# A change to a kernel

A Trainium2 kernel in Tile. Each change is traced through the code before it is run; then its result is given, and at the end why.

## The inputs

From the reference program:

~~~python
D_MODEL = 1024
BATCH = 1
SEQ = 512
DEPTH = 2
GRID_W = 64
CTX_LEN = 256
HEAD_DIM = 64
GROUP_WIDTH = D_MODEL // 4
MIX_WIDTH = 4 * GROUP_WIDTH
S5_WIDTH = GROUP_WIDTH
S5_CH = 16
S5_GROUPS = S5_WIDTH // S5_CH
S5_STATE = 64
NA_HEADS = GROUP_WIDTH // HEAD_DIM
NA_KR = 8
NA_KC = 16
GQA_Q_HEADS = GROUP_WIDTH // HEAD_DIM
GQA_KV_HEADS = max(GQA_Q_HEADS // 2, 1)
GQA_GROUP = GQA_Q_HEADS // GQA_KV_HEADS
GQA_BLOCK = 128
LRU_WIDTH = GROUP_WIDTH
LRU_BLOCKS = GROUP_WIDTH // HEAD_DIM
LRU_BLOCK_DIM = LRU_WIDTH // LRU_BLOCKS
LRU_CONV = 4
LRU_C = 8.0
D_FF = ((8 * D_MODEL // 3 + 127) // 128) * 128
FFN_RES = 0.5
ROPE_BASE = 10000.0
EPS = 1e-6
N_MOD = 9
IN_SPLITS = (S5_WIDTH,
             NA_HEADS * HEAD_DIM, NA_HEADS * HEAD_DIM, NA_HEADS * HEAD_DIM,
             GQA_Q_HEADS * HEAD_DIM, GQA_KV_HEADS * HEAD_DIM, GQA_KV_HEADS * HEAD_DIM,
             LRU_WIDTH, LRU_WIDTH)
IN_COLS = sum(IN_SPLITS)
~~~

The reference program's inputs, by name, type and shape:

~~~text
x: float32 [1, 512, 1024]
c: float32 [1, 1024]
ctx: float32 [1, 256, 1024]
c_ctx: float32 [1024]
w_ada: float32 [2, 1024, 9216]
b_ada: float32 [2, 9216]
g_ffn1: float32 [2, 1024]
w_ffn1_in: float32 [2, 1024, 5632]
w_ffn1_out: float32 [2, 2816, 1024]
g_mix: float32 [2, 1024]
w_in: float32 [2, 1024, 2048]
w_out: float32 [2, 1024, 1024]
s5_lambda_re: float32 [2, 2, 16, 64]
s5_lambda_im: float32 [2, 2, 16, 64]
s5_log_step: float32 [2, 2, 16]
s5_b_re: float32 [2, 2, 16, 64, 16]
s5_b_im: float32 [2, 2, 16, 64, 16]
s5_c_re: float32 [2, 2, 16, 16, 64]
s5_c_im: float32 [2, 2, 16, 16, 64]
s5_d: float32 [2, 256]
s5_w_glu: float32 [2, 256, 256]
na_rpb: float32 [2, 4, 15, 31]
gqa_q_norm: float32 [2, 64]
gqa_k_norm: float32 [2, 64]
lru_conv_w: float32 [2, 4, 256]
lru_conv_b: float32 [2, 256]
lru_w_a: float32 [2, 2, 4, 64, 64]
lru_b_a: float32 [2, 2, 256]
lru_w_x: float32 [2, 2, 4, 64, 64]
lru_b_x: float32 [2, 2, 256]
lru_lambda: float32 [2, 2, 256]
g_ffn2: float32 [2, 1024]
w_ffn2_in: float32 [2, 1024, 5632]
w_ffn2_out: float32 [2, 2816, 1024]
g_final: float32 [1024]
~~~

## The kernel

This version passes the check below. Parts that the changes do not touch are left out, as marked.

~~~python
import math
from contextlib import ExitStack, contextmanager
import numpy as np
import concourse.bass as bass
import concourse.tile as tile
from concourse import mybir
from concourse._compat import with_exitstack
F32 = mybir.dt.float32
F32R = mybir.dt.float32r
AF = mybir.ActivationFunctionType
ALU = mybir.AluOpType
P = 128
D = 1024
NT = D // P
TL = 512
TC = 256
TT = TL + TC
DFF = 2816
NFF = DFF // P
# ... lines 20 to 33 stand in the diff
    def __init__(self, ctx, tc, A, out):
        self.tc, self.nc, self.A, self.out = tc, tc.nc, A, out
        self.ctx = ctx
        ent = ctx.enter_context
        self.const = ent(tc.tile_pool(name="const", bufs=1))
        self.small = ent(tc.tile_pool(name="small", bufs=4))
        self.wraw = ent(tc.tile_pool(name="wraw", bufs=5))
        self.wb = ent(tc.tile_pool(name="wb", bufs=4))
        self.psb = ent(tc.tile_pool(name="psb", bufs=2, space=bass.MemoryType.PSUM))
        self.psm = ent(tc.tile_pool(name="psm", bufs=2, space=bass.MemoryType.PSUM))
        self.dram = ent(tc.tile_pool(name="dram", bufs=1, space=bass.MemoryType.DRAM))
        self.pool = ent(tc.tile_pool(name="p", bufs=1))
        self.uid = 0
        self.held = {}
        self.zs = self.xs = None
        self.room(Z_SLOTS, 0)
    def t(self, tag, dt=F32):
        if tag == "z" and self.zs is None:
            tag = "l"
        if tag in SLOTS:
            return self.pool.tile([P, W], dt, name=self.nm(tag), tag=tag, bufs=SLOTS[tag])
        return {"z": self.zs, "x": self.xs}[tag].tile([P, W], dt, name=self.nm(tag), tag=tag)
    def room(self, z, x):
        for name, n in (("xs", x), ("zs", z)):
            held = self.held.pop(name, None)
            if held:
                held.__exit__(None, None, None)
            setattr(self, name, None)
        for name, n in (("xs", x), ("zs", z)):
            if n:
                self.held[name] = self.tc.tile_pool(name=self.nm(name), bufs=n, reuse_waits="tile")
                setattr(self, name, self.held[name].__enter__())
    def bank(self, name, tag="psm"):
        return self.psm.tile([P, 512], F32, name=self.nm(name), tag=tag)
    def nm(self, s):
        self.uid += 1
        return f"{s}_{self.uid}"
    def setup(self):
        nc, c = self.nc, self.const
        self.ident = c.tile([P, P], F32, name="ident")
        nc.gpsimd.dma_start(self.ident, self.A["k_ident"])
        self.ones = c.tile([P, 1], F32, name="ones")
# ... lines 76 to 78 left out
        self.R = c.tile([P, TT], F32, name="R")
# ... lines 80 to 93 left out
        raws = [[], []]
# ... lines 95 to 106 left out
    def setup_rest(self):
# ... lines 108 to 117 left out
        for t, s in ((self.perm, "k_perm"), (self.bones, "k_bones")):
            nc.sync.dma_start(t, self.A[s])
    def load_rpb(self):
# ... lines 121 to 123 left out
        z = self.const.tile([1, 64], F32, name="zrow")
# ... lines 125 to 127 left out
        nc.sync.dma_start(self.rpb[64:64 + m].unsqueeze(0), self.A["na_rpb"].rearrange("l h a b -> (l h a b)").unsqueeze(0))
# ... lines 129 to 131 left out
    def load_vectors(self, l, names=None):
        nc, A = self.nc, self.A
        pk = self.small.tile([P, TT], F32, name=self.nm("pack"), tag="sq", bufs=2)[:, :P]
        if l < 2:
            q = nc.scalar if l == 0 and names == self.FIRST else nc.sync
            r0 = n = 0 if names == self.FIRST else self.row0[self.ROWS[2][0]]
            for name, r in names:
                src = A[name][l]
# ... lines 140 to 143 left out
            if names == self.REST:
                for i, name in enumerate(("gqa_q_norm", "gqa_k_norm")):
                    for hh in range(2):
                        q.dma_start(pk[n - r0 + i:n - r0 + i + 1, hh * 64:hh * 64 + 64], A[name][l][None, :])
                n += 2
        else:
            r0, n = 0, 24
            nc.scalar.dma_start(pk[0:8, :], A["c"][0].rearrange("(a p) -> a p", p=P))
            nc.scalar.dma_start(pk[8:16, :], A["c_ctx"].rearrange("(a p) -> a p", p=P))
            nc.scalar.dma_start(pk[16:24, :], A["g_final"].rearrange("(a p) -> a p", p=P))
        ps = self.bank("pv", "pst")
# ... lines 155 to 163 stand in the diff
    def load_rows(self, t, b):
        raw = self.t("g")
        src = self.A["x"][0, t * P:(t + 1) * P, :] if t < 4 else self.A["ctx"][0, (t - 4) * P:(t - 3) * P, :]
        self.nc.sync.dma_start(raw[:, :512], src[:, b * 512:(b + 1) * 512])
        return raw
    def transpose_rows(self, raws):
        nc = self.nc
        self.h = []
        for j in range(NT):
            ps = self.psb.tile([P, 1024], F32, name=self.nm("px"), tag="psb")
            for t in range(6):
                o = (j % 4) * P
                nc.tensor.transpose(ps[:, t * P:(t + 1) * P], raws[j // 4][t][:, o:o + P], self.ident)
            h = self.t("e")
            (nc.vector.tensor_copy if j % 2 else nc.scalar.copy)(h[:, :TT], ps[:, :TT])
            self.h.append(h)
            self.sq_tile(j, TT, nc.vector)
    def park(self):
        self.hd = self.dram.tile([NT, P, TT], F32, name=self.nm("hd"))
        for j in range(NT):
# ... lines 184 to 187 left out
    def ada_first(self, q0, groups, tags):
        nc = self.nc
        st, kg = {}, groups // 2
        def rows(k0, part=None):
            src = self.A["w_ada"][0, :, q0 * 512:q0 * 512 + 1024].rearrange("(k p) c -> p k c", p=P)
            for k in range(k0, k0 + 2) if part != 1 else ():
                for q in range(2):
                    st[k, q] = self.t(tags[2 * k + q])[:, :512]
                    nc.sync.dma_start(st[k, q], src[:, k, q * 512:(q + 1) * 512])
            if part == 0:
                return
            if k0 == 0:
                st["ps"] = self.bank("pa")
            ps = st["ps"]
            for k in range(k0, k0 + 2):
                for q in range(2):
                    o = 32 * (q * kg + k % kg)
                    nc.tensor.matmul(ps[o:o + 2, :], lhsT=self.s2[:, k, :], rhs=st[k, q], start=(k < kg), stop=(k >= NT - kg))
            if k0 + 2 == NT:
                done()
        def done():
            ps, arow = st["ps"], self.t("z")[:, :512]
            nc.vector.memset(arow, 0.0)
            for q in range(groups):
                nc.scalar.copy(arow[32 * q:32 * q + 2, :], ps[32 * q:32 * q + 2, :])
            pt = self.bank("pt", "pst")
            for b in range(4):
                nc.tensor.transpose(pt[:, b * P:(b + 1) * P], arow[:, b * P:(b + 1) * P], self.ident)
            src = pt.rearrange("p (b q g r) -> p g q b r", b=4, g=kg, q=4 // kg)[:, :, :2, :, 0:2]
            self.ada_add(0, 4 * q0, [src[:, g] for g in range(kg)])
        return [lambda part=None, k=k: rows(k, part) for k in range(0, NT, 2)]
    def ada_add(self, l, c, parts):
        n = parts[0].shape[1] * parts[0].shape[2]
        out = self.mods[l][:, c:c + n, :].rearrange("p (q b) r -> p q b r", b=parts[0].shape[2])
        bias = self.col(l, "b_ada", c, n).rearrange("p (q b) -> p q b", b=parts[0].shape[2]).unsqueeze(3).to_broadcast(list(out.shape))
        for i, x in enumerate(parts):
# ... lines 224 to 254 stand in the diff
        g = self.col(l, gname, 0, 8).unsqueeze(2).to_broadcast([P, NT, 2])
        self.nc.vector.scalar_tensor_tensor(gs, self.mods[l][:, 8 * mi:8 * mi + 8, :], 1.0, g, ALU.add, ALU.mult)
        return gs
    def gate(self, l, mi, f):
        gt = self.small.tile([P, NT, 2], F32, name=self.nm("gt"), tag="gt", bufs=2)
        self.nc.vector.tensor_scalar_mul(gt, self.mods[l][:, 8 * mi:8 * mi + 8, :], f)
        return gt
    def segs(self, nt):
        return ((0, TL, 0),) if nt == TL else ((0, TL, 0), (TL, TT, 1))
    def hg_shift(self, j, l, mi):
        h, lo = self.hg[j]
        sh = self.mods[l][:, 8 * mi + j, :]
        self.nc.scalar.copy(h[:, 0:2], sh)
        self.nc.vector.tensor_sub(lo[:, 0:2], sh, h[:, 0:2].bitcast(F32))
    def hg_tile(self, j, l, mi, gs, nt):
        nc = self.nc
        if j == 0:
            self.hg, self.sx = [], None
        h, lo = self.t("g", F32R), self.t("g", F32R)
        self.hg.append((h, lo))
        if mi is not None:
            self.hg_shift(j, l, mi)
        for a, b, i in self.segs(nt):
            nc.scalar.activation(h[:, 2 + a:2 + b], self.h[j][:, a:b], AF.Copy, scale=gs[:, j, i:i + 1])
            nc.vector.scalar_tensor_tensor(lo[:, 2 + a:2 + b], self.h[j][:, a:b], gs[:, j, i:i + 1],
                                           h[:, 2 + a:2 + b].bitcast(F32), ALU.mult, ALU.subtract)
        if mi is not None:
            self.sq_tile(j, nt)
    def sq_tile(self, j, nt, eng=None):
# ... lines 284 to 286 left out
        else:
            sq = self.small.tile([P, TT], F32, name=self.nm("sq"), tag="sq", bufs=2)
            nc.scalar.square(sq[:, :nt], self.h[j][:, :nt])
            (eng or nc.gpsimd).tensor_add(self.ssq[:, :nt], self.ssq[:, :nt], sq[:, :nt])
    def exp_small(self, pool, out, x):
        V, sh = self.nc.vector, list(out.shape)
        k, r, p = (pool.tile(sh, F32, name=self.nm(t), tag=t + str(sh[1]), bufs=1) for t in ("ex_k", "ex_r", "ex_p"))
        i = pool.tile(sh, mybir.dt.int32, name=self.nm("ex_i"), tag="ex_i" + str(sh[1]), bufs=1)
        V.tensor_scalar(r, x, -104.0, 89.0, ALU.max, ALU.min)
        V.tensor_scalar(k, r, LOG2E, ROUND, ALU.mult, ALU.add)
        V.tensor_scalar_add(k, k, -ROUND)
        V.tensor_scalar_max(k, k, -127.0)
        for c in (LN2_1, LN2_2):
            V.scalar_tensor_tensor(r, k, -c, r, ALU.mult, ALU.add)
        V.tensor_scalar(p, r, 1.0 / 5040, 1.0 / 720, ALU.mult, ALU.add)
# ... lines 302 to 304 left out
        V.tensor_scalar(i, k, 127.0, 8388608.0, ALU.add, ALU.mult)
        V.tensor_mul(out, p, i.bitcast(F32))
    def rsqrt(self, r, src, scale):
        V, sh = self.nc.vector, list(r.shape)
        v, t = (self.small.tile([P, int(np.prod(sh[1:]))], F32, name=self.nm(x), tag=x + str(len(sh)), bufs=2) for x in ("rs_v", "rs_t"))
# ... lines 310 to 312 left out
        V.tensor_scalar(v, src, scale, EPS, ALU.mult, ALU.add)
        V.tensor_scalar(t.bitcast(I32), v.bitcast(I32), 1, None, ALU.logical_shift_right)
        V.tensor_scalar(r.bitcast(I32), t.bitcast(I32), -1.0, 1597463007.0, ALU.mult, ALU.add)
        for _ in range(3):
            V.scalar_tensor_tensor(t, r, -0.5, r, ALU.mult, ALU.mult)
            V.tensor_mul(t, t, v)
            V.scalar_tensor_tensor(r, t, 1.5, r, ALU.add, ALU.mult)
    def rms_factor(self, nt):
        nc = self.nc
        n = nt // P
        ps = self.bank("pr", "pst")
        for i in range(n):
            nc.tensor.matmul(ps[:, i:i + 1], lhsT=self.ssq[:, i * P:(i + 1) * P], rhs=self.ones, start=True, stop=True)
        r = self.small.tile([P, 8], F32, name=self.nm("r6"), tag="r6")
        self.rsqrt(r[:, :n], ps[:, :n], 1.0 / D)
        for b in range(0, n, 4):
            m = min(4, n - b)
            pb = self.bank("pb", "pst")
            for i in range(m):
# ... lines 332 to 362 stand in the diff
        for k in range(kn):
            xh, xl = xs(k)
            for i, (wt, xt) in enumerate(((hi, xl), (lo, xh), (hi, xh))):
                for dst, (a, b) in chunks:
                    nc.tensor.matmul(dst, lhsT=wt[k], rhs=xt[:, a:b], start=(k == 0 and i == 0),
                                     stop=(k == kn - 1 and i == 2))
    def hgx(self, k):
        return self.hg[k]
# ... lines 371 to 375 left out
    def in_tile(self, w, nt):
        ps = self.psb.tile([P, 1024], F32, name=self.nm("pi"), tag="psb")
        self.mm(self.in_chunks(ps, nt), w, self.hgx, NT)
        return ps
    def in_chunks(self, ps, nt):
        o, m = self.at(nt), nt // 2 + 2
        return (ps[:, o - 2:512], (0, m)), (ps[:, 512:o + nt], (m, nt + 2))
    def in_pair(self, wa, wb, nt, late):
        ps = [self.psb.tile([P, 1024], F32, name=self.nm("pi"), tag="psb") for _ in range(2)]
        for i in (1, 0):
            for p, w in zip(ps, (wa, wb)):
                self.mm(self.in_chunks(p, nt)[i:i + 1], w, self.hgx, NT)
# ... lines 388 to 420 stand in the diff
            tb = self.t("z")
            nc.vector.tensor_copy(bc, pa[:, t0 - 2:t0])
            nc.vector.tensor_mul(ta[:, :nt], pa[:, t0:t0 + nt], self.R[:, :nt])
            for a, b, i in self.segs(nt):
                nc.scalar.activation(ta[:, a:b], ta[:, a:b], AF.Silu, bias=bc[:, i:i + 1])
            for a, b, p in parts:
                nc.vector.tensor_mul(tb[:, a:b], p, self.R[:, a:b])
            for a, b, i in self.segs(nt):
                nc.vector.scalar_tensor_tensor(tb[:, a:b], tb[:, a:b], pb[:, t0 - 2 + i:t0 - 1 + i], ta[:, a:b], ALU.add, ALU.mult)
# ... lines 430 to 436 stand in the diff
                if f == f0 + fn - 1:
# ... lines 438 to 444 stand in the diff
                self.last_group(w_out, f0, fn, raw, u, gate)
                continue
            for j in range(NT):
                if j and j % 2 == 0:
                    raw = self.wload(w_out, f0, fn, j * P)
                w = self.wsplit(raw, fn, (j % 2) * P)
                ps = self.psb.tile([P, 1024], F32, name=self.nm("po"), tag="psb")
                self.mm(self.halves(ps, nt) if nt > TL else ((ps[:, :nt], (0, nt)),), w, lambda k: u[f0 + k], fn)
                self.residual(j, ps, gate, nt)
                if last:
                    finish(j)
            f0 += fn
        for hs in hooks:
            for hk in hs:
                hk()
    def u_parts(self, tb, nt):
        uh = self.t("l", F32R)
        ul = self.t("l", F32R)
        self.nc.scalar.copy(uh[:, :nt], tb)
        self.nc.gpsimd.tensor_sub(ul[:, :nt], tb, uh[:, :nt].bitcast(F32))
        return uh, ul
    LO = W // 2
    def st_tile(self, kk, l, mi, gs, nt):
        nc = self.nc
        if kk == 0:
            self.sx = []
        m, w = nt // 2, nt // 2 + 2
        X = [self.t(self.xtag.pop(0), F32R) for _ in range(7)]
        hi = [x[:, :w] for x in X]
        lo = [x[:, self.LO:self.LO + w] for x in X]
        b11, b12, b21, b22 = (x[:, o:o + w] for x in (self.t("l"), self.t("l" if kk == 3 else "e")) for o in (0, self.LO))
        for j, d0, d1 in ((2 * kk, b11, b12), (2 * kk + 1, b21, b22)):
            nc.gpsimd.tensor_copy(d0[:, 0:2], self.mods[l][:, 8 * mi + j, :])
            nc.gpsimd.memset(d1[:, m:w], 0.0)
            for a, b, i in self.segs(nt):
                for dst, c0, c1 in ((d0[:, 2:w], 0, m), (d1, m, nt)):
                    p, q = max(a, c0), min(b, c1)
                    if p < q:
                        nc.scalar.activation(dst[:, p - c0:q - c0], self.h[j][:, p:q], AF.Copy, scale=gs[:, j, i:i + 1])
        def two(i, x):
            nc.scalar.copy(hi[i], x)
            nc.vector.tensor_sub(lo[i], x, hi[i].bitcast(F32))
        E = nc.vector if kk == 3 else nc.gpsimd
        two(0, b11)
        two(1, b21)
        E.tensor_sub(b11, b12, b11)
        E.tensor_sub(b12, b22, b12)
        two(5, b22)
        E.tensor_sub(b22, b22, b11)
        two(2, b22)
        two(3, b11)
        two(4, b12)
# ... lines 497 to 537 stand in the diff
        V.tensor_add(c11, product(1, w), c21)
        V.tensor_add(c21, product(2, w), c21)
        V.tensor_add(c12, product(3, m), c21[:, :m])
        p = product(4, w)
# ... lines 542 to 554 stand in the diff
    def residual(self, j, ps, gate, nt):
        o = self.at(nt) if nt > TL else 0
        for a, b, i in self.segs(nt):
            self.nc.vector.scalar_tensor_tensor(self.h[j][:, a:b], ps[:, o + a:o + b], gate[:, j, i:i + 1], self.h[j][:, a:b],
                                                ALU.mult, ALU.add)
    def last_group(self, w_out, f0, fn, raw, u, gate):
        self.tok = [[self.t("g")[:, :512] for _ in range(2)] for _ in range(4)]
        ws = []
        H = TL // 2
        for j in range(NT):
            if j and j % 2 == 0:
                raw = self.wload(w_out, f0, fn, j * P)
            ws.append(self.split_kept(raw, fn, j))
        for hf in range(2):
            c = slice(hf * H, hf * H + H)
            for j in range(NT):
                ps = self.bank("po")[:, :H] if j % 2 else self.psb.tile([P, 1024], F32, name=self.nm("po"), tag="psb")[:, :H]
                self.mm(((ps, (c.start, c.stop)),), ws[j], lambda k: u[f0 + k], fn)
                h = self.h[j][:, c]
                self.nc.vector.scalar_tensor_tensor(h, ps, gate[:, j, 0:1], h, ALU.mult, ALU.add)
                self.final_tile(j, hf, c)
                if hf and j == SUMS_AT:
                    self.sums(0, slice(0, H))
                if hf and j == FINAL_AT:
                    self.final(0)
        self.final(1)
# ... lines 581 to 593 stand in the diff
        sq = self.ssq[:, c]
        if j:
            sq = self.small.tile([P, TT], F32, name=self.nm("sq"), tag="sq", bufs=2)[:, c]
        nc.scalar.square(sq, self.h[j][:, c])
        if j and not (end and hf):
            nc.gpsimd.tensor_add(self.ssq[:, c], self.ssq[:, c], sq)
        self.sq = sq
        hs, g = self.t("z")[:, c], self.cols[2][:, 16 + j:17 + j]
        end = end and hf
        if end:
# ... lines 604 to 606 left out
        if end:
            self.sums(hf, c)
        ps = self.bank("pf", "pst")
        for i in range(2):
            nc.tensor.transpose(ps[:, i * P:(i + 1) * P], hs[:, i * P:(i + 1) * P], self.ident)
        for i in range(2):
            (nc.scalar.copy if i or end or not hf else nc.vector.tensor_copy)(self.tok[2 * hf + i][j // 4][:, j % 4 * P:j % 4 * P + P],
                                                                    ps[:, i * P:(i + 1) * P])
    def sums(self, hf, c):
        nc = self.nc
        ps = self.bank("pr", "psm")
        for i in range(2):
            for k, t in enumerate((self.ssq[:, c], self.sq)[:hf + 1]):
                nc.tensor.matmul(ps[:, i:i + 1], lhsT=t[:, i * P:(i + 1) * P], rhs=self.ones, start=(k == 0), stop=(k == hf))
        self.r = self.small.tile([P, 8], F32, name=self.nm("r6"), tag="r6")
# ... lines 622 to 632 left out
LOG2PI = 1.0 / (2.0 * math.pi)
PI_1 = 6.28125
PI_2 = 0.0019340515136718750
PI_3 = 2.0 * math.pi - PI_1 - PI_2
NC5 = 95
AHEAD = 2000
# ... lines 639 to 644 left out
class Mixer:
    def __init__(self, net, l, need_ctx):
        self.n, self.l, self.need_ctx = net, l, need_ctx
        self.nc, self.tc, self.A = net.nc, net.tc, net.A
        self.ntq = TT if need_ctx else TL
        self.Y = [None] * NT
        self.out = {}
        self.parts = {}
    def t(self, tag, dt=F32, w=TT):
        return self.n.t(tag, dt)[:, :w]
    def psb(self, name):
        return self.n.psb.tile([P, 1024], F32, name=self.n.nm(name), tag="psb")
    def small_t(self, w, tag, bufs=6):
        return self.n.small.tile([P, w], F32, name=self.n.nm(tag), tag=tag, bufs=bufs)
    def unit_t(self, tag, bufs=3):
        return self.X.tile([P, TT], F32, name=self.n.nm(tag), tag=tag, bufs=bufs)
    def run(self, w_in, w_out, gate, finish):
        n, nt = self.n, self.ntq
        self.w_in = w_in
# ... lines 664 to 682 stand in the diff
            self.held.__exit__(None, None, None)
        if name:
            self.held = self.tc.tile_pool(name=self.n.nm(name), bufs=1, reuse_waits="tile")
            self.X = self.held.__enter__()
    TILES = ((0, 1, "e", 0), (1, 1, "e", 0), (12, 1, "e", 0), (13, 1, "e", 0), (8, 0, "e", 0), (9, 0, "e", 0),
             (10, 1, "e", 0), (11, 1, "e", 0), (14, 0, "e", 0), (15, 0, "e", 0), (2, 0, "l", -1), (3, 0, "l", -1),
             (4, 1, "l", 1), (5, 1, "l", 1), (6, 1, "l", 1), (7, 1, "l", 1))
    def beside(self):
        self.scratch("x5")
        lru, s5 = self.lru(), self.s5()
        self.units = self.attention()
        step = lambda g, k=1: lambda: [next(g) for _ in range(k)]
        side = {1: [self.s5_in], 2: [step(lru), step(s5)], 3: [step(s5), step(lru)], 4: [step(s5), step(lru, 2)],
                5: [step(s5), step(lru)], 6: [step(s5), step(lru, 2)], 7: [step(s5), step(lru), self.gqa_norm],
                8: [step(s5), self.gqa_scale], 9: [step(s5), self.gqa_turn], 10: [step(s5), self.lru_gate],
                11: [lambda: self.scratch("pp"), step(self.units, FIRST_UNITS)]}
        for i in range(12, 15):
            side[i] = [step(self.units, UNITS[self.l])]
        return side
    def evac(self, ps, nt, tag, way):
        n, nc = self.n, self.nc
        with self.tc.high_priority(offset=AHEAD):
            bc = n.small.tile([P, 2], F32, name=n.nm("bc"), tag="bc")
# ... lines 706 to 708 left out
            if way:
                rows = lambda v: v[:, :TL].rearrange("p (r c) -> p r c", r=8)
                nc.vector.tensor_mul(by_columns(out[:, :TL], way), rows(ps[:, o:o + TL]), rows(n.R))
                if nt > TL:
                    nc.vector.tensor_mul(out[:, TL:nt], ps[:, o + TL:o + nt], n.R[:, TL:nt])
            else:
                nc.vector.tensor_mul(out[:, :nt], ps[:, o:o + nt], n.R[:, :nt])
# ... lines 716 to 718 left out
    def split(self, src, nt, tag="l", slow=False):
        nc = self.nc
        hi, lo = self.t("l", F32R), self.t(tag, F32R)
# ... lines 722 to 727 left out
    def lru(self):
        n, nc, l, A = self.n, self.nc, self.l, self.A
        col = n.col
        wl = []
        for gi, w in enumerate((A["lru_w_a"], A["lru_w_x"])):
# ... lines 733 to 743 left out
        for gi, bn in enumerate(("lru_b_a", "lru_b_x")):
            nc.vector.tensor_scalar_mul(hb[:, 4 * gi:4 * gi + 4], col(l, bn, 0, 4), 0.5)
        self.hl = []
        for ct in range(2):
# ... lines 748 to 755 left out
            st = []
# ... lines 757 to 777 left out
            for dr, (r, i, a, s) in enumerate(st):
                nc.gpsimd.tensor_mul(i, i, r)
                z = (lambda v: v) if dr == 0 else rev
                last = s[:, TT - 1:TT] if dr == 0 else s[:, TL:TL + 1]
# ... lines 782 to 790 left out
        nc, nt = self.nc, self.ntq
# ... lines 792 to 817 left out
        self.nc.tensor.matmul(dst, lhsT=q, rhs=kl[:, a:b], start=True, stop=False)
        self.nc.tensor.matmul(dst, lhsT=q, rhs=kh[:, a:b], start=False, stop=True)
    def softmax(self, p, s, acc, bias=None, r=-1.0):
# ... lines 821 to 824 left out
        nc.vector.tensor_tensor_reduce(p, s, bias, r, 3.0e38, ALU.add, ALU.min, accum_out=mx)
# ... lines 826 to 828 left out
        ps = n.bank("pt", "pst")
# ... lines 830 to 834 left out
        todo, at = [], {}
# ... lines 836 to 853 left out
    def group(self, units, done):
        st = {}
        out = []
        m = len(units)
        for u, (score, blocks, vs) in enumerate(units):
            def first(u=u, score=score):
# ... lines 860 to 862 left out
            def second(u=u, blocks=blocks):
                p = st[u]
                pt = self.unit_t("PT", 4)
# ... lines 866 to 888 left out
        ps = n.bank("py", "pst")
# ... lines 890 to 894 left out
    def ctx_units(self, qs, ks, vs, y, r=lambda qi, hh: -1.0):
# ... lines 896 to 900 left out
                ps = self.psb("pc")
# ... lines 902 to 907 left out
    def gqa_norm(self):
# ... lines 909 to 915 left out
        for i, (src, m) in enumerate(zip(self.gts, self.nts)):
            sq = self.t("l")
# ... lines 918 to 925 left out
        for src, m in zip(self.gts[:2], self.nts):
# ... lines 927 to 934 left out
    def gqa_scale(self):
        n, nc = self.n, self.nc
        src = self.gts[2]
        for a, b, _ in n.segs(TT):
            pb = n.bank("pb", "pst")
# ... lines 940 to 947 left out
        for src in self.gts:
# ... lines 949 to 954 left out
    def stack_q(self, src, nt, scale=1.0, tag="g"):
# ... lines 956 to 964 left out
    def stack_k(self, src, hh, tag="g"):
# ... lines 966 to 984 left out
        n, nc, nt = self.n, self.nc, self.ntq
# ... lines 986 to 998 left out
                ps = self.psb("ps")
# ... lines 1000 to 1012 left out
    def na_gather(self, head):
        nc, d = self.nc, self.n.rpb
        g = self.t("e")
        rows = g[:, :384].rearrange("(c r) x -> r c x", r=8)
# ... lines 1017 to 1020 left out
    def na_bias(self, gs, v):
        G = self.nc.gpsimd
# ... lines 1023 to 1030 left out
        n, nc, nt = self.n, self.nc, self.ntq
# ... lines 1032 to 1056 left out
                ps = self.psb("ps")[:, :512]
# ... lines 1058 to 1085 left out
    def s5(self):
        n, nc, co, X = self.n, self.nc, self.n.s5c[self.l], self.X
        V, G = nc.vector, nc.gpsimd
# ... lines 1089 to 1092 left out
        def first(pr):
# ... lines 1094 to 1146 left out
        for pr in range(9):
            cur = first(pr) if pr < 8 else None
            if prev:
                with self.tc.high_priority(offset=-LAG):
                    second(*prev)
            prev = cur
            yield
        yield
    def s5_glu(self):
        n, nc, l, nt = self.n, self.nc, self.l, self.ntq
        nch = nt // 8
        ys, parts = [], []
        for i in range(2):
# ... lines 1160 to 1164 left out
            parts.append(self.split(z, nt))
            ys.append(z)
        raw = n.wload(self.A["s5_w_glu"][l], 0, 2, 0)
        for m in range(2):
            ps = self.psb("pg")
            n.mm(tuple((ps[:, a:b], (a, b)) for a, b, _ in n.segs(nt)), n.wsplit(raw, 2, m * P), lambda k: parts[k], 2)
            sg = self.t("l")
            nc.scalar.activation(sg[:, :nt], ps[:, :nt], AF.Tanh, scale=0.5)
            nc.gpsimd.tensor_scalar(sg[:, :nt], sg[:, :nt], 0.5, 0.5, ALU.mult, ALU.add)
            nc.gpsimd.tensor_mul(ys[m][:, :nt], ys[m][:, :nt], sg[:, :nt])
            self.Y[m] = ys[m]
    ORDER = (6, 7, 0, 1, 4, 5, 2, 3)
    def part(self, k):
        self.parts[k] = self.split(self.Y[k], self.ntq, "l" if k in (4, 5, 2) else "e" if k == 3 else "g", k in self.ORDER[:4])
    def out_proj(self, w_out, gate, finish):
        n, nt = self.n, self.ntq
# ... lines 1181 to 1189 stand in the diff
                xh, xl = self.parts[k]
                for i, (wt, xt) in enumerate(((hi, xl), (lo, xh), (hi, xh))):
                    for dst, (a, b) in ch:
                        self.nc.tensor.matmul(dst, lhsT=wt[k], rhs=xt[:, a:b], start=(c == 0 and i == 0),
                                              stop=(c == NT - 1 and i == 2))
            n.unpark(j, nt)
            n.residual(j, ps, gate, nt)
            finish(j)
def mixed(units, more):
    for i in range(0, len(more), 2):
        at = MIX_AT + 2 * i
        units[at:at] = more[i:i + 2]
    return units
def rev(ap):
    (p, (st, cnt)) = [list(x) for x in ap.ap]
    return bass.AP(ap.tensor, ap.offset + (cnt - 1) * st, [p, [-st, cnt]])
def by_columns(ap, way):
    st = [list(x) for x in ap.ap]
    return bass.AP(ap.tensor, ap.offset + (504 if way < 0 else 0), [st[0], [1, 8], [8 * way, 64]])
def tables():
# ... lines 1210 to 1226 left out
    for v, (c0, w0) in enumerate(((0, 0), (16, 8), (48, 32))):
# ... lines 1228 to 1243 left out
class S5Coef:
    def __init__(self, net, l):
        self.n, self.l = net, l
        self.nc, self.tc, self.A = net.nc, net.tc, net.A
# ... lines 1248 to 1252 left out
    def steps(self):
        pool = lambda x: self.tc.tile_pool(name=self.n.nm(x), bufs=1, reuse_waits="tile")
        def first():
# ... lines 1256 to 1263 left out
        def last():
# ... lines 1265 to 1267 left out
        st = [first, second, lambda: self.load(0)]
# ... lines 1269 to 1275 left out
    def base(self):
        n, nc, A, l = self.n, self.nc, self.A, self.l
        V = nc.vector
# ... lines 1279 to 1285 left out
        for i, src in enumerate((A["s5_lambda_re"], A["s5_lambda_im"])):
# ... lines 1287 to 1291 left out
        ps = n.bank("pl")
# ... lines 1293 to 1340 left out
        for m in (1, 2, 4):
            t3 = tp[:, :32 * m].rearrange("p (a b) -> p a b", b=32)
            br, bi = (z[:, m].unsqueeze(1).to_broadcast([P, m, 32]) for z in (AR, AI))
            lo, up = slice(1, m + 1), slice(m + 1, 2 * m + 1)
# ... lines 1345 to 1354 left out
    def load(self, d):
        n, nc, A, l = self.n, self.nc, self.A, self.l
        self.B = [self.s("B0", 256), self.s("B1", 256)]
        for i, src in enumerate((A["s5_b_re"], A["s5_b_im"])):
# ... lines 1359 to 1374 left out
        V = nc.vector
        def t(tag):
            return self.W.tile([P, 16, 16], F32, name=n.nm(tag), tag=tag)
# ... lines 1378 to 1392 left out
    def tables(self):
        n, nc = self.n, self.nc
        V, G = nc.vector, nc.gpsimd
        pc, ps_ = (self.W.tile([P, 7, 16], F32, name=n.nm(x), tag=x) for x in ("pwc", "pws"))
# ... lines 1397 to 1407 left out
        c2, s2 = self.s("tc2", 16), self.s("ts2", 16)
# ... lines 1409 to 1413 left out
        for g in range(0, 16, 4):
            tb = [self.W.tile([P, 4, NC5], F32, name=n.nm(x), tag=x) for x in ("tbc", "tbs", "tbt")]
# ... lines 1416 to 1433 left out
            pair = lambda z: z.rearrange("p (a b) c -> p a (b c)", b=2)
            for d in range(2):
                k = 8 * d + g // 2
                for ri in range(2):
                    dst = self.tab[64 * ri:64 * ri + 64, k:k + 2]
# ... lines 1439 to 1441 left out
    def weights(self, g0):
        n, nc = self.n, self.nc
        G = nc.gpsimd
# ... lines 1445 to 1448 left out
        def t(tag):
            return self.W.tile([P, 2, P], F32, name=n.nm(tag), tag=tag)
# ... lines 1451 to 1459 left out
        W = t("ww0")
        combine(W, self.BB, 0, 1)
        ps = n.bank("pw")
        rows = W
        if d == 1:
            rows = t("wr")
            v = [list(x) for x in rows.ap]
            for i in range(2):
                nc.scalar.copy(bass.AP(rows.tensor, rows.offset + i * P + 112, [v[0], [-16, 8], [1, 16]]),
                               W[:, i].rearrange("p (s h) -> p s h", s=8))
        for i in range(2):
            nc.tensor.transpose(ps[:, i * P:(i + 1) * P], rows[:, i], n.ident)
# ... lines 1472 to 1477 left out
        nc.scalar.copy(wt, ps[:, 0:256])
# ... lines 1479 to 1483 left out
    def toeplitz(self):
# ... lines 1485 to 1488 left out
            for s in range(d, 8):
                o = (7 + s if d == 0 else 7 - s) * 16
                nc.sync.dma_start(self.kk[:, :, o:o + 16].rearrange("g h x -> h g x"), K[16 * s:16 * s + 16, 16 * d:16 * d + 16])
        kk = self.kk
        for s in range(8):
            src = bass.AP(kk.tensor, kk.offset + 16 * s, [[240, 16], [3840, 16], [1, P]])
            nc.sync.dma_start(self.td[16 * s:16 * s + 16], src)
ADA_2 = 9
# ... lines 1497 to 1504 stand in the diff
@with_exitstack
def body(ctx: ExitStack, tc: tile.TileContext, A, out):
    n = Net(ctx, tc, A, out)
    n.setup()
    n.s5c = [S5Coef(n, l) for l in range(2)]
    for l in range(2):
        last = l == 1
        hooks = [[] for _ in range(NFF)]
        if l == 0:
            for i, f in enumerate([s for q in (4, 5) for s in n.ada_steps(0, q)]):
                hooks[i].append(f)
            spread(hooks, [s for q in range(6, 18) for s in n.ada_steps(0, q)], 5)
        else:
            spread(hooks, [s for q in range(ADA_2, 18) for s in n.ada_steps(1, q)])
        for i, st in enumerate(n.s5c[l].steps()):
            hooks[S5_FIRST[i] if i < 3 else S5_AT + (i - 3) * S5_BY // 20].append(st)
        st = {}
# ... lines 1522 to 1528 stand in the diff
            else:
                n.hg_tile(j, l, m, st[key], nt)
        n.ffn(l, A["w_ffn1_in"][l], A["w_ffn1_out"][l], lambda: n.gate(l, 2, 0.5), TT, fin, hooks,
              None if l else n.setup_rest)
        n.rms_factor(TT)
        nt = TL if last else TT
        mx = Mixer(n, l, not last)
        mx.run(A["w_in"][l], A["w_out"][l], n.gate(l, 5, 1.0), lambda j: fin(j, l, "ffn2", "g_ffn2", 6, nt))
# ... lines 1537 to 1545 stand in the diff
_INS = ["x", "c", "ctx", "c_ctx", "w_ada", "b_ada", "g_ffn1", "w_ffn1_in", "w_ffn1_out", "g_mix", "w_in", "w_out",
        "s5_lambda_re", "s5_lambda_im", "s5_log_step", "s5_b_re", "s5_b_im", "s5_c_re", "s5_c_im", "s5_d", "s5_w_glu",
        "na_rpb", "gqa_q_norm", "gqa_k_norm", "lru_conv_w", "lru_conv_b", "lru_w_a", "lru_b_a", "lru_w_x", "lru_b_x",
        "lru_lambda", "g_ffn2", "w_ffn2_in", "w_ffn2_out", "g_final"]
def kernel(**inputs):
    import concourse.bacc as bacc
    from concourse.bass_utils import run_bass_kernel_spmd
    nc = bacc.Bacc("TRN2", target_bir_lowering=False, num_devices=1)
    given = {name: np.ascontiguousarray(inputs[name]) for name in _INS}
    given.update(tables())
    arrays, A = {}, {}
    for name, a in given.items():
        arrays[f"in_{name}_dram"] = a
        A[name] = nc.dram_tensor(f"in_{name}_dram", a.shape, mybir.dt.from_np(a.dtype), kind="ExternalInput").ap()
    out = nc.dram_tensor("out_0_dram", (1, TL, D), F32, kind="ExternalOutput").ap()
    with tile.TileContext(nc, schedule_with_timeline_sim=True) as tc:
        body(tc, A, out)
    r = run_bass_kernel_spmd(nc, [arrays], core_ids=[0])
    return r.results[0]["out_0_dram"]
~~~

## The check

Each version is built for the chip and then run in the instruction-level simulator with its race detector on. The run must end, and the outputs must be finite and agree with the reference within bounds. A version can fail by a data race, a semaphore race, a deadlock, NaN or inf, wrong values, a read of memory that it has not written, or a refusal by the build. The simulator fills memory that was never written with NaN and refuses most reads of bytes that still belong to an earlier tile. Tile gives a tile its slot at its first write; tiles of one tag take their slots in the order in which the code first writes them, while other ready work may be reordered; a deadlock over slots is found when the kernel is built.

## Change 1, to the kernel above

~~~diff
--- before.py
+++ after.py
@@ -20,14 +20,13 @@
 EPS = 1e-6
 SLOTS = {"e": 8, "l": 12, "g": 16}
 Z_SLOTS, X_SLOTS = 5, 12
-W_BUFS = {"wh": 4, "wl": 4, "ws": 3}
+W_BUFS = {"wh": 2, "wl": 2, "ws": 1}
 W = TT + 4
 LOG2E = 1.0 / math.log(2.0)
 LN2_1 = 0.693359375
 LN2_2 = math.log(2.0) - LN2_1
 ROUND = 12582912.0
 FF = (4, 4, 4, 4, 3, 3)
-FF_ST = (3, 3, 3, 3, 3, 3, 4)
 FINAL_AT = 2
 SUMS_AT = 1
 class Net:
@@ -155,9 +154,16 @@
         nc.tensor.transpose(ps[:, :n - r0], pk[:n - r0, :], self.ident[:n - r0, :n - r0])
         nc.vector.tensor_copy(self.cols[l][:, r0:n], ps[:, :n - r0])
         if l == 2:
-            self.s2 = self.const.tile([P, NT, 2], F32, name="s2")
+            self.s2w = self.const.tile([P, 2 * NT + 30], F32, name="s2w")
+            nc.vector.memset(self.s2w, 0.0)
+            self.s2 = self.s2w[:, :2 * NT].rearrange("p (k r) -> p k r", r=2)
             for i in range(2):
                 nc.scalar.activation(self.s2[:, :, i], self.cols[2][:, 8 * i:8 * i + 8], AF.Silu)
+            self.sel = self.const.tile([P, 2], F32, name="sel")
+            strips = self.ident.rearrange("p (g x) -> p g x", g=4)[:, :, 0:2]
+            nc.vector.tensor_add(self.sel, strips[:, 0], strips[:, 1])
+            for g in (2, 3):
+                nc.vector.tensor_add(self.sel, self.sel, strips[:, g])
     def col(self, l, name, i=0, n=1):
         o = self.row0[name] + i
         return self.cols[l][:, o:o + n]
@@ -224,31 +230,25 @@
             self.nc.vector.tensor_tensor(out, x, out if i else bias, ALU.add)
     def ada_steps(self, l, q):
         nc = self.nc
-        acc = []
+        st = {}
         def rows(k0):
+            if k0 == 0:
+                st["ps"] = self.bank("pa", "pst")
             for k in range(k0, k0 + 4):
                 if k % 2 == 0:
                     raw = self.wraw.tile([P, 2, 512], F32, name=self.nm("wa"), tag="wraw")
                     nc.sync.dma_start(raw, self.A["w_ada"][l, k * P:(k + 2) * P, q * 512:(q + 1) * 512].rearrange("(k p) c -> p k c", p=P))
-                for r in range(2):
-                    s = self.s2[:, k, r:r + 1]
-                    if k == 0:
-                        acc.append(self.small.tile([P, TT], F32, name=self.nm("acc"), tag="sq", bufs=2)[:, :512])
-                        nc.vector.tensor_scalar_mul(acc[r], raw[:, k % 2], s)
-                    else:
-                        nc.vector.scalar_tensor_tensor(acc[r], raw[:, k % 2], s, acc[r], ALU.mult, ALU.add)
+                o = 32 * (k % 4)
+                nc.tensor.matmul(st["ps"][o:o + 32], lhsT=self.s2w[:, 2 * k:2 * k + 32], rhs=raw[:, k % 2], start=(k < 4), stop=(k >= 4))
             if k0:
                 done()
         def done():
-            ps, arow = self.bank("pa")[:, :256], self.t("z")[:, :256]
-            for i in range(4):
-                nc.tensor.matmul(ps[32 * i:32 * i + 32], lhsT=self.ones.to_broadcast([P, 32]), rhs=acc[i // 2][:, i % 2 * 256:i % 2 * 256 + 256],
-                                 start=True, stop=True)
-            nc.scalar.copy(arow, ps)
-            pt = self.bank("pt", "pst")[:, :256]
-            for b in range(2):
-                nc.tensor.transpose(pt[:, b * P:(b + 1) * P], arow[:, b * P:(b + 1) * P], self.ident)
-            self.ada_add(l, 4 * q, [pt.rearrange("p (b r h x) -> p h b r x", b=2, r=2, h=2)[:, :, :, :, 0]])
+            arow = self.t("z")[:, :512]
+            nc.scalar.copy(arow, st["ps"])
+            pt = self.bank("pt")[:, :8]
+            for b in range(4):
+                nc.tensor.matmul(pt[:, 2 * b:2 * b + 2], lhsT=arow[:, b * P:(b + 1) * P], rhs=self.sel, start=True, stop=True)
+            self.ada_add(l, 4 * q, [pt.rearrange("p (q b r) -> p q b r", q=1, r=2)])
         return [lambda k=k: rows(k) for k in (0, 4)]
     def gain_scale(self, l, gname, mi):
         gs = self.small.tile([P, NT, 2], F32, name=self.nm("gs"), tag="gs", bufs=2)
@@ -332,31 +332,25 @@
                 nc.tensor.matmul(pb[:, i * P:(i + 1) * P], lhsT=r[:, b + i:b + i + 1].to_broadcast([P, P]), rhs=self.ident,
                                  start=True, stop=True)
             nc.scalar.copy(self.R[:, b * P:(b + m) * P], pb[:, :m * P])
-    def wload(self, src, k0, kn, c0, cn=256):
-        step = 2 if kn > 4 else 1
-        out = []
-        for i in range(step):
-            ks = list(range(i, kn, step))
-            raw = self.wraw.tile([P, len(ks), cn], F32, name=self.nm("wr"), tag="wraw")
-            rows = src[k0 * P:(k0 + kn) * P, c0:c0 + cn].rearrange("(k s p) c -> s p k c", p=P, s=step)
-            self.nc.sync.dma_start(raw, rows[i])
-            out.append((raw, ks))
-        return out
+    def wload(self, src, k0, kn, c0, cn=2 * P, apart=False):
+        raw = self.wraw.tile([P, kn, cn], F32, name=self.nm("wr"), tag="wraw")
+        rows = src[k0 * P:(k0 + kn) * P, c0:c0 + cn]
+        if apart:
+            for i, r in enumerate(rows.rearrange("(k s p) c -> s p k c", p=P, s=2)):
+                self.nc.sync.dma_start(raw[:, i * kn // 2:(i + 1) * kn // 2], r)
+        else:
+            self.nc.sync.dma_start(raw, rows.rearrange("(k p) c -> p k c", p=P))
+        return raw
     def wtile(self, tag, dt=F32R):
-        return self.wb.tile([P, 4, P], dt, name=self.nm(tag), tag=tag, bufs=W_BUFS[tag])
+        return self.wb.tile([P, 8, P], dt, name=self.nm(tag), tag=tag, bufs=W_BUFS[tag])
     def two(self, src):
         nc, k = self.nc, src.shape[1]
         hi, lo = (self.wtile(t)[:, :k] for t in ("wh", "wl"))
         nc.scalar.copy(hi, src)
         nc.vector.tensor_sub(lo, src, hi.bitcast(F32))
-        return hi, lo
-    def wsplit(self, raw, kn, o):
-        hi, lo = [None] * kn, [None] * kn
-        for t, ks in raw:
-            h, l = self.two(t[:, :, o:o + P])
-            for i, k in enumerate(ks):
-                hi[k], lo[k] = h[:, i], l[:, i]
-        return hi, lo
+        return [hi[:, i] for i in range(k)], [lo[:, i] for i in range(k)]
+    def wsplit(self, raw, kn, o=0):
+        return self.two(raw[:, :kn, o:o + P])
     def mm(self, chunks, w, xs, kn):
         nc = self.nc
         hi, lo = w
@@ -388,33 +382,31 @@
             if i:
                 late()
         return ps
-    def ffn(self, l, w_in, w_out, gate, nt, finish, hooks=(), late=None, groups=FF):
+    def ffn(self, l, w_in, w_out, gate, nt, finish, hooks=(), late=None):
         nc, tc = self.nc, self.tc
         hooks = list(hooks)
         raws = {}
         def pair(f):
             if f >= NFF:
                 return
-            raws[f] = (self.wload(w_in, 0, NT, f * P), self.wload(w_in, 0, NT, DFF + f * P))
+            raws[f] = [self.wload(w_in, 0, NT, o + f * P, P, bool(self.sx)) for o in (0, DFF)]
         def ff_in(f):
-            if f % 2 == 0:
-                pair(f)
-            ra, rb = raws[f - f % 2]
-            o = (f % 2) * P
+            pair(f)
+            ra, rb = raws.pop(f)
             if self.sx:
-                return self.st_in(ra, rb, o, nt)
+                return self.st_in(ra, rb, nt)
             t0, m = self.at(nt), nt // 2
             if late and f == 0:
-                pa, pb = self.in_pair(self.wsplit(ra, NT, o), self.wsplit(rb, NT, o), nt, late)
+                pa, pb = self.in_pair(self.wsplit(ra, NT), self.wsplit(rb, NT), nt, late)
                 parts = ((0, nt, pb[:, t0:t0 + nt]),)
             else:
-                pa = self.in_tile(self.wsplit(ra, NT, o), nt)
+                pa = self.in_tile(self.wsplit(ra, NT), nt)
                 if f == 0:
                     pb, pc = self.bank("pi"), self.bank("pi")
-                    self.mm(((pb[:, t0 - 2:512], (0, m + 2)), (pc[:, :m], (m + 2, nt + 2))), self.wsplit(rb, NT, o), self.hgx, NT)
+                    self.mm(((pb[:, t0 - 2:512], (0, m + 2)), (pc[:, :m], (m + 2, nt + 2))), self.wsplit(rb, NT), self.hgx, NT)
                     parts = ((0, m, pb[:, t0:512]), (m, nt, pc[:, :m]))
                 else:
-                    pb = self.in_tile(self.wsplit(rb, NT, o), nt)
+                    pb = self.in_tile(self.wsplit(rb, NT), nt)
                     parts = ((0, nt, pb[:, t0:t0 + nt]),)
             bc = self.small.tile([P, 2], F32, name=self.nm("bc"), tag="bc")
             ta = self.t("z")
@@ -430,7 +422,7 @@
             return self.u_parts(tb[:, :nt], nt)
         u = {0: ff_in(0)}
         f0 = 0
-        for gi, fn in enumerate(groups):
+        for gi, fn in enumerate(FF):
             for f in range(f0, f0 + fn):
                 if f + 1 < NFF:
                     u[f + 1] = ff_in(f + 1)
@@ -438,7 +430,7 @@
                     raw = self.wload(w_out, f0, fn, 0)
                 for hk in (hooks.pop(0) if hooks else ()):
                     hk()
-            last = gi == len(groups) - 1
+            last = gi == len(FF) - 1
             if gi == 0:
                 gate = gate()
             if last and not finish:
@@ -497,41 +489,31 @@
         E.tensor_sub(b21, b21, b22)
         two(6, b21)
         self.sx.append(list(zip(hi, lo)))
-    def st_weights(self, ra, rb, o):
+    def st_weights(self, ra, rb):
         G = self.nc.gpsimd
-        a11, a12 = (t[:, :, o:o + P] for t, _ in ra)
-        a21, a22 = (t[:, :, o:o + P] for t, _ in rb)
-        def new():
-            return self.wtile("ws", F32)
-        yield self.two(a11)
-        yield self.two(a12)
-        s1, s2 = new(), new()
+        (a11, a12), (a21, a22) = ((t[:, :4], t[:, 4:]) for t in (ra, rb))
+        def parts(w):
+            hi, lo = self.two(w)
+            for i in range(0, len(hi), 4):
+                yield hi[i:i + 4], lo[i:i + 4]
+        s12 = self.wtile("ws", F32)
+        s2, s1 = s12[:, :4], s12[:, 4:]
+        yield from parts(ra)
         G.tensor_add(s1, a21, a22)
         G.tensor_sub(s2, s1, a11)
-        s4 = new()
-        G.tensor_sub(s4, a12, s2)
-        yield self.two(s2)
-        yield self.two(s1)
-        s3 = new()
-        G.tensor_sub(s3, a11, a21)
-        yield self.two(s3)
-        yield self.two(s4)
-        yield self.two(a22)
-    def st_in(self, ra, rb, o, nt):
+        yield from parts(s12)
+        G.tensor_sub(a11, a11, a21)
+        G.tensor_sub(a12, a12, s2)
+        yield from parts(ra)
+        yield from parts(a22)
+    def st_in(self, ra, rb, nt):
         nc, V = self.nc, self.nc.vector
         m, w = nt // 2, nt // 2 + 2
         ta, tb = self.t("z"), self.t("z")
-        ws = self.st_weights(ra, rb, o)
-        ps = []
+        ws = self.st_weights(ra, rb)
         def product(i, n):
-            if i in (2, 3, 6):
-                dst = self.bank("pi")
-            else:
-                if i in (0, 4):
-                    ps.append(self.psb.tile([P, 1024], F32, name=self.nm("pi"), tag="psb"))
-                dst = ps[-1][:, 512 * (i % 4):512 * (i % 4) + 512]
-            hi, lo = next(ws)
-            self.mm(((dst[:, :n], (0, n)),), ([hi[:, k] for k in range(4)], [lo[:, k] for k in range(4)]), lambda k: self.sx[k][i], 4)
+            dst = self.bank("pi") if i % 2 else self.psb.tile([P, 1024], F32, name=self.nm("pi"), tag="psb")
+            self.mm(((dst[:, :n], (0, n)),), next(ws), lambda k: self.sx[k][i], 4)
             return dst[:, :n]
         c11, c12, c21, c22 = ta[:, :w], ta[:, w:w + m], tb[:, :w], tb[:, w:w + m]
         nc.scalar.copy(c21, product(0, w))
@@ -542,13 +524,12 @@
         V.tensor_add(c21, p, c21)
         V.tensor_add(c22, p[:, :m], c12)
         V.tensor_add(c12, product(5, m), c12)
-        V.tensor_add(c21, product(6, w), c21)
-        R = self.R[:, :nt]
-        a_, b_ = ta[:, 2:2 + nt], tb[:, 2:2 + nt]
-        V.tensor_mul(a_, a_, R)
+        a_, b_, R = ta[:, 2:2 + nt], tb[:, 2:2 + nt], self.R[:, :nt]
+        nc.gpsimd.tensor_mul(a_, a_, R)
         for a, b, i in self.segs(nt):
             nc.scalar.activation(a_[:, a:b], a_[:, a:b], AF.Silu, bias=ta[:, i:i + 1])
-        V.tensor_mul(b_, b_, R)
+        V.tensor_add(c21, product(6, w), c21)
+        nc.gpsimd.tensor_mul(b_, b_, R)
         for a, b, i in self.segs(nt):
             V.scalar_tensor_tensor(b_[:, a:b], b_[:, a:b], tb[:, i:i + 1], a_[:, a:b], ALU.add, ALU.mult)
         return self.u_parts(b_, nt)
@@ -581,13 +562,12 @@
     def split_kept(self, raw, kn, j):
         nc = self.nc
         o = j % 2 * P
-        src = raw[0][0][:, :, o:o + P]
+        src = raw[:, :, o:o + P]
         if j < 2 or j > 5:
-            hi, lo = self.two(src)
-        else:
-            hi, lo = (self.t("g", F32R)[:, :kn * P].rearrange("p (k c) -> p k c", k=kn) for _ in range(2))
-            nc.scalar.copy(hi, src)
-            nc.vector.tensor_sub(lo, src, hi.bitcast(F32))
+            return self.two(src)
+        hi, lo = (self.t("g", F32R)[:, :kn * P].rearrange("p (k c) -> p k c", k=kn) for _ in range(2))
+        nc.scalar.copy(hi, src)
+        nc.vector.tensor_sub(lo, src, hi.bitcast(F32))
         return [hi[:, k] for k in range(kn)], [lo[:, k] for k in range(kn)]
     def final_tile(self, j, hf, c):
         nc, end = self.nc, j == NT - 1
@@ -664,19 +644,17 @@
         n.park()
         side = self.beside()
         for i, (jt, m, tag, way) in enumerate(self.TILES):
-            if i % 2 == 0:
-                with self.tc.high_priority(offset=AHEAD):
-                    raw = n.wload(self.w_in, 0, NT, (jt - jt % 2) * P)
             with self.tc.high_priority(offset=AHEAD):
-                w = n.wsplit(raw, NT, (i % 2) * P)
+                w = n.wsplit(n.wload(self.w_in, 0, NT, jt * P, P), NT)
             self.out[jt] = self.evac(n.in_tile(w, TT if m else nt), TT if m else nt, tag, way)
             for f in side.get(i, ()):
                 f()
         for _ in self.units:
             pass
         self.scratch(None)
-        n.room(0, X_SLOTS)
-        n.xtag = ["g"] * (SLOTS["g"] - 4) + ["x"] * X_SLOTS + ["g"] * 4
+        if self.need_ctx:
+            n.room(0, X_SLOTS)
+            n.xtag = ["g"] * (SLOTS["g"] - 4) + ["x"] * X_SLOTS + ["g"] * 4
         self.out_proj(w_out, gate, finish)
     def scratch(self, name):
         if hasattr(self, "X"):
@@ -1181,9 +1159,7 @@
         for k in self.ORDER[4:]:
             self.part(k)
         for j in range(NT):
-            if j % 2 == 0:
-                raw = n.wload(w_out, 0, NT, j * P)
-            hi, lo = n.wsplit(raw, NT, (j % 2) * P)
+            hi, lo = n.wsplit(n.wload(w_out, 0, NT, j * P, P), NT)
             ps = self.psb("po")
             ch = n.halves(ps, nt) if nt > TL else ((ps[:, :nt], (0, nt)),)
             for c, k in enumerate(self.ORDER):
@@ -1497,8 +1473,9 @@
 S5_FIRST = (1, 1, 4)
 S5_AT = 7
 S5_BY = 13
-def spread(hooks, steps, first=0, groups=FF):
-    ends = [sum(groups[:i + 1]) - 1 for i in range(len(groups))]
+STRASSEN = ((0, "ffn2"),)
+def spread(hooks, steps, first=0):
+    ends = [sum(FF[:i + 1]) - 1 for i in range(len(FF))]
     free = [f for f in range(first, NFF) if f not in ends]
     for i, s in enumerate(steps):
         hooks[free[i * len(free) // len(steps)]].append(s)
@@ -1522,7 +1499,7 @@
         def fin(j, l=l, key="mix", gname="g_mix", m=3, nt=TT):
             if j == 0:
                 st[key] = n.gain_scale(l, gname, m + 1)
-            if key == "ffn2":
+            if (l, key) in STRASSEN:
                 if j % 2:
                     n.st_tile(j // 2, l, m, st[key], nt)
                 n.sq_tile(j, nt)
@@ -1537,9 +1514,9 @@
         n.rms_factor(nt)
         hooks = [[] for _ in range(NFF)]
         if not last:
-            spread(hooks, [s for q in range(ADA_2) for s in n.ada_steps(1, q)], 0, FF_ST)
+            spread(hooks, [s for q in range(ADA_2) for s in n.ada_steps(1, q)])
         end = None if last else lambda j: fin(j, 1, "ffn1", "g_ffn1", 0, TT)
-        n.ffn(l, A["w_ffn2_in"][l], A["w_ffn2_out"][l], lambda: n.gate(l, 8, 0.5), nt, end, hooks, groups=FF_ST)
+        n.ffn(l, A["w_ffn2_in"][l], A["w_ffn2_out"][l], lambda: n.gate(l, 8, 0.5), nt, end, hooks)
         n.room(0 if last else Z_SLOTS, 0)
         if not last:
             n.rms_factor(TT)
~~~

### Trace

1. Hunks in order.
   - Constants: `W_BUFS` falls from 4/4/3 to 2/2/1; `FF_ST` goes.
   - `load_vectors`: new `s2w` [P, 46], `s2` a view of it, new `sel` [P, 2].
   - `ada_steps`: VectorE accumulation becomes matmuls into a `pst` bank; `done` uses a `psm` bank.
   - `wload`/`wtile`/`wsplit`: one raw tile instead of a list; `wh`, `wl`, `ws` grow to [P, 8, P].
   - `ffn`/`ff_in`: two 128-column loads per f, at columns `f * P` and `DFF + f * P`; groups always `FF`.
   - `st_weights`/`st_in`: paired splits, in-place GpSimd sums in `ra`, products alternating psb/psm.
   - `split_kept`: indexes `raw` directly.
   - `run`/`out_proj`: one load per tile; `room(0, X_SLOTS)` only with `need_ctx`.
   - `spread`, `fin`: Strassen only for `(0, "ffn2")`; layer 1 ffn2 takes `hg_tile`.

2. Space. `wh` was 4 x 4 x 128 x 4 B = 8192 B and is now 2 x 8 x 128 x 4 B = 8192 B; `wl` likewise. `ws` goes from 6144 to 4096 B. A `wraw` tile stays at 4096 B (8 x 128 or 4 x 256 floats), 5 slots. `s2w` and `sel` add under 200 B. No growth of note.

3. `s2w`: who writes columns 16 to 45? `nc.vector.memset(self.s2w, 0.0)` covers all 46 columns and the Silu activations then fill the first 16. The last window at k = 7 is `2*k:2*k+32` = 14:46, inside the tile. `sel` sums four 2-column strips of `ident`, giving ones at partitions 32g + r, column r, so it picks rows 0 and 1 of each quadrant.

4. Ada accumulation. k = 0 writes partitions 0-31 with `start=(k < 4)`, k = 3 writes 96-127, k = 4 returns to 0-31 with start False and stop True, and k = 7 ends quadrant 3. The Trainium skill's PSUM page says that a `first_mm` clears a bank's bits only on the quadrants that the output touches, so the four chains in one bank do not disturb each other. All 128 rows are written before `nc.scalar.copy(arow, st["ps"])`. Rows beyond 0 and 1 hold other k's finite products, and `sel` multiplies them by zero. The result `pt[:, 2b:2b+2]` rearranges to [P, 1, 4, 2], giving n = 4 in `ada_add`. Sums are right.

5. Can the `pst` bank held from `rows(0)` to `rows(4)` stall? The tag has 2 slots and the steps of each q are listed consecutively, so one bank is held and one circulates for the other `pst` users visible here. Nothing in those lines needs two more at once.

6. `apart` load: `rearrange("(k s p) c -> s p k c", s=2)` has 2 halves; `raw[:, 0:4]` and `raw[:, 4:8]` are written. `a11, a12` are even and odd k, as before. Iterating an AP directly is new here (the old code indexed `rows[i]`); whether the AP supports that is not settled by the printed lines, a small build risk.

7. `st_weights`: `parts(ra)` yields a11, a12; `parts(s12)` yields s2, s1; then `a11 - a21` and `a12 - s2` overwrite `ra` after its split has read it, an order that Tile tracks; then s3, s4, then a22. That is the old product order 0 to 6. `ws` with one slot: the next `s12` is first written after all readers of the former stand in the code. `wh`/`wl` tiles are consumed two products at a time, at most two live. The added GpSimd multiplies touch only SBUF `ta`, `tb`, `R`. This closes.

8. `in_pair` keeps two weight splits live through both halves: two `wh` and two `wl`, exactly the new 2 slots. It fits.

9. Are there callers that keep more than two splits? `last_group` runs for layer 1 ffn2, because `end = None if last` meets `if last and not finish`. It first fills `ws` for all eight j with `ws.append(self.split_kept(raw, fn, j))`, and only then issues matmuls. `split_kept` has `if j < 2 or j > 5: return self.two(src)`, so j = 0, 1, 6, 7 each take one `wh` and one `wl`; j = 2..5 use `g`. Four tiles of each tag are kept. Formerly `W_BUFS` gave 4, and with fn = 4 each split took one tile, an exact fit. Now fn = 3, still one tile per split, and there are 2 slots.

10. Could reuse still work out? Slot 0 holds ws[0], slot 1 holds ws[1]. ws[6] is first written by `nc.scalar.copy(hi, src)` and needs ws[0] or ws[1] released. Each is read in both trips of `for hf in range(2)`: the last readers of ws[0] and ws[1] are the matmuls at hf = 1, j = 0 and j = 1.
    Between these stands hf = 0, j = 6: it reads ws[6] into a `psb` tile. The hf = 1, j = 0 matmul writes a later `psb` tile, and first writes of one tag follow code order. So hf = 1, j = 0 cannot precede hf = 0, j = 6. For odd j the `psm` tag "po" bank gives the same order: hf = 0, j = 7 before hf = 1, j = 1.

11. The chain is therefore: ws[6] waits for release of ws[0]; ws[0] is released by the hf = 1, j = 0 matmul; its `psb` tile stands behind that of hf = 0, j = 6; that one waits for ws[6]. ws[1] gives no way out: its release at hf = 1, j = 1 lies behind hf = 0, j = 7, which needs ws[7], later still than ws[6] in the same tag. The cycle holds on every schedule.

12. Remaining places. Layer 1 `hg_tile` takes 16 `g` tiles while `out_proj` still holds four `g` parts; the last four wait for the j = 7 matmuls, which need none of those `hg` tiles, so they are freed. `t("z")` works with `zs` open or closed, by its fallback to "l"; whether `park` touches that lies in left-out lines.

13. Weighing: arithmetic, bank use and shapes trace clean; the AP iteration is a minor unknown. The certain fault is the slot cycle of `wh`/`wl` in `last_group`, four kept tiles against two slots, which should surface as a deadlock when the build schedules the tiles.

Verdict before the run: it deadlocks (chance of passing: 4 in 100).

### Result

The version deadlocked.

~~~text
DeadlockException: Deadlock detected!
Tile wh_4153_26632 (needed by I-26634, InstTensorCopy from kernel.py::349) is waiting for a slot of tag 'wh' of pool 'wb' (bufs=2); all of that tag's slots are held by wh_4138_26602, wh_4140_26606.
If the tiles on a line above must be live at the same time, raise bufs= for their tag or give some of them another tag.
  line 1538, in kernel: with tile.TileContext(nc, schedule_with_timeline_sim=True) as tc:
~~~

## Trying a fix

Steps 9 to 11 found it: `split_kept` in `last_group` asks tag `wh` for four kept tiles and W_BUFS gives 2. In the message wh_4138_26602 and wh_4140_26606 match ws[0] and ws[1], and wh_4153_26632, needed by I-26634, matches ws[6].

~~~diff
--- before.py
+++ after.py
@@ -564,7 +564,6 @@
         o = j % 2 * P
         src = raw[:, :, o:o + P]
-        if j < 2 or j > 5:
-            return self.two(src)
-        hi, lo = (self.t("g", F32R)[:, :kn * P].rearrange("p (k c) -> p k c", k=kn) for _ in range(2))
+        kept = self.t("g", F32R)
+        hi, lo = (kept[:, i * kn * P:(i + 1) * kn * P].rearrange("p (k c) -> p k c", k=kn) for i in range(2))
         nc.scalar.copy(hi, src)
         nc.vector.tensor_sub(lo, src, hi.bitcast(F32))
~~~

With fn = 3, `hi` and `lo` take 2 x 3 x 128 = 768 of the 772 columns of one `g` tile. Eight splits then take eight `g` tiles, as j = 2..5 alone did, and `tok` takes eight more: 16 of 16 slots. No `wh` or `wl` tile is kept, and no space is added. The `g` count stays exact, so a left-out use of `g` in `final` would matter no more than before. A value fault or race hidden behind the deadlock is the main risk. Chance of passing: 85 in 100.

The patched version passed the check.

The run confirms that packing `hi` and `lo` into one `g` tile lifts the deadlock and that the check finds no second fault behind it; the patched version was not run on a chip. The patch cures the fault. The splits of j = 0, 1, 6, 7 now wait for `g` slots that `hg` held. The message also offers more slots for `wh` and `wl`; that would take more space, and it was not tried.

## Why change 1 failed

The rule is in the setting and the message: tiles of one tag that must be live together may not exceed its `bufs`, since a slot returns only after the last reader. Before the change `W_BUFS` gave `wh` and `wl` four slots each, exactly what `last_group` keeps. Doubling the tile to [P, 8, P] did not help there, because `split_kept` still took a whole tile for three planes.

On a chip. The build stops while the instructions are being ordered, so no program exists and nothing reaches a chip.

The trace in hindsight. The forecast was right, by the real cause. Step 9 decided it by counting four kept `wh`/`wl` tiles against 2 slots; steps 10 and 11 closed the cycle.

Step 12's count of four `g` parts holds: `part` uses "l" for k in (4, 5, 2) and "e" for 3, so k = 6, 7, 0, 1 put only their lo in `g`, the hi coming from "l".

Step 6's doubt about iterating an AP is settled: the patched version keeps that loop and passes. Step 12's remark on `park` rested on left-out lines.

To carry over. When a change cuts the slots of a tag, even if it makes the tiles larger, find every caller that must keep several of those tiles live together and count tiles, not bytes; here the bytes of `wh` stayed equal while four kept tiles met two slots.
